# A change to a kernel

A Trainium2 kernel in Tile. Each change is traced through the code before it is run; then its result is given, and at the end why.

## The inputs

From the reference program:

~~~python
D_MODEL = 1024
BATCH = 1
SEQ = 512
DEPTH = 1
DEC_BATCH = 8
DEC_SEQ = 8
PAST_LEN = 256
PAGE_SIZE = 128
H_A = 8
HD_A = 64
W_A = H_A * HD_A
DECAY_LORA = 64
AAA_LORA = 64
GATE_LORA = 128
RWKV_SPLITS = [W_A, 2 * W_A, 3 * W_A, 3 * W_A + DECAY_LORA, 3 * W_A + DECAY_LORA + AAA_LORA]
RWKV_COLS = 3 * W_A + DECAY_LORA + AAA_LORA + GATE_LORA
H_B = 4
HD_B = 64
W_B = H_B * 2 * HD_B
DIFF_COLS = 3 * W_B
GATE_COLS = 2 * D_MODEL
N_COLS = RWKV_COLS + DIFF_COLS + GATE_COLS
D_FF = 4 * D_MODEL
Q_BLOCK = 128
NORM_EPS = 1e-6
GN_EPS = 64e-5
SUBLN_EPS = 1e-5
NEG = -1e30
kernel_name = "rwkv7_diffattn_gated_hybrid_step"
~~~

The reference program's inputs, by name, type and shape:

~~~text
x_prompt: float32 [1, 512, 1024]
x_sample: float32 [8, 8, 1024]
cache_k: float32 [1, 20, 128, 4, 128]
cache_v: float32 [1, 20, 128, 4, 128]
state_rwkv: float32 [1, 8, 8, 64, 64]
state_shift: float32 [1, 8, 1024]
page_table: int32 [8, 2]
w_in: float32 [1, 1024, 5376]
mu_shift: float32 [1, 1792]
w0: float32 [1, 512]
w2: float32 [1, 64, 512]
a0: float32 [1, 512]
a2: float32 [1, 64, 512]
g2: float32 [1, 128, 512]
k_k: float32 [1, 512]
k_a: float32 [1, 512]
r_k: float32 [1, 8, 64]
ln_x_w: float32 [1, 512]
ln_x_b: float32 [1, 512]
lam_q1: float32 [1, 64]
lam_k1: float32 [1, 64]
lam_q2: float32 [1, 64]
lam_k2: float32 [1, 64]
subln_g: float32 [1, 128]
w_br_a: float32 [1, 512, 1024]
w_br_b: float32 [1, 512, 1024]
w_out: float32 [1, 1024, 1024]
g_mix: float32 [1, 1024]
g_ffn: float32 [1, 1024]
w_up: float32 [1, 1024, 4096]
w_down: float32 [1, 4096, 1024]
g_final: float32 [1024]
~~~

## The kernel

This version passes the check below. Parts that the changes do not touch are left out, as marked.

~~~python
import math
from contextlib import ExitStack, contextmanager, nullcontext
import concourse.bass as bass
import concourse.tile as tile
from concourse import mybir
from concourse._compat import with_exitstack
F32 = mybir.dt.float32
F32R = mybir.dt.float32r
I32 = mybir.dt.int32
AF = mybir.ActivationFunctionType
ALU = mybir.AluOpType
AX = mybir.AxisListType
P = 128
D = 1024
KT = D // P
NPR = 512
NB = 8
NS = 64
NT = NPR + NS
NX = NT + NB
HA = 8
HB = 4
DFF = 4096
NCH = 9
KAPPA = 0.5 * math.exp(-0.5)
HALF = ((0, 288), (288, 288))
HALFX = ((0, 288), (288, 296))
V_MU, V_W0, V_A0, V_KK, V_KA, V_RK, V_LW, V_LB, V_GM, V_GF, V_GO, V_SUB, V_END = (
    0, 14, 18, 22, 26, 30, 34, 38, 42, 50, 58, 66, 67)
C_ID, C_OB, C_M, C_MS, C_LM, C_I32, C_HS, C_SEL, C_MB, C_CM, C_END = (
    0, 128, 256, 384, 512, 672, 704, 706, 738, 746, 748)
@with_exitstack
def tile_hybrid_step(ctx, tc, xT, xsT, ktab, vtab, s0T, ptab, w_in, vecs, w2a2, g2, lamv,
# ... lines 34 to 36 left out
    PE, VE, AE, GE = nc.tensor, nc.vector, nc.scalar, nc.gpsimd
    PS = bass.MemoryType.PSUM
    def pool(name, bufs=1, stack=ctx, **kw):
        return stack.enter_context(tc.tile_pool(name=name, bufs=bufs, **kw))
    def f32(ap):
        return ap.bitcast(F32)
    ring = {"job": 0}
    def act(out, in_, func=AF.Copy, **kw):
        ring["act"] = AE.activation(out=out, in_=in_, func=func, **kw)
    def tt(out, a, b, op, eng=None):
        ins = (eng or VE).tensor_tensor(out=out, in0=a, in1=b, op=op)
        if eng is None:
            ring["tt"] = ins
    def stt(out, a, s, b, op0, op1):
        VE.scalar_tensor_tensor(out=out, in0=a, scalar=s, in1=b, op0=op0, op1=op1)
    def ts(out, a, s1, op0, s2=None, op1=ALU.bypass, eng=None):
        (eng or VE).tensor_scalar(out=out, in0=a, scalar1=s1, scalar2=s2, op0=op0, op1=op1)
    def mm(out, lhsT, rhs, start=True, stop=True):
        ring["mm"] = PE.matmul(out=out, lhsT=lhsT, rhs=rhs, start=start, stop=stop)
        return ring["mm"]
    def tr(out, in_, idn):
        ring["mm"] = PE.transpose(out=out, in_=in_, identity=idn)
    def bc(ap, shape):
        return ap.broadcast_to(shape)
    FEED, LATE, FILL = -1000000, 500000, 1000000
    @contextmanager
    def prio(at):
        was, tc.cur_priority = tc.cur_priority, at
        yield
        tc.cur_priority = was
    MUL, ADD, SUB, MAX = ALU.mult, ALU.add, ALU.subtract, ALU.max
# ... lines 68 to 72 left out
    stat = pool("stat", 2)
    def bank(name):
        return psw.tile([P, 512], F32, tag="w", name=name)
    def tbank(name):
        return psc.tile([P, 512], F32, tag="t", name=name)
    def cbank(i, name):
        return (psy if i else psc).tile([P, 512], F32, tag=f"c{i}", name=name)
    vec = const.tile([P, V_END], F32, name="vec")
    nc.scalar.dma_start(out=vec, in_=vecs)
    c = const.tile([P, C_END], F32, name="cst_sb")
    nc.scalar.dma_start(out=c, in_=cst)
    ident = c[:, C_ID:C_ID + P]
    onesblk = c[:, C_OB:C_OB + P]
    ones1 = const.tile([P, 1], F32, name="ones1")
    VE.memset(ones1, 1.0)
    onesD = const.tile([P, 1], F32, name="onesD")
    VE.memset(onesD, 1.0 / D)
    warm = const.tile([P, 1], F32, name="warm")
    with prio(FEED - 1):
        act(warm, ones1)
    mhalf = const.tile([P, 20], F32, name="mhalf")
    GE.memset(mhalf, -0.5)
    onesP = const.tile([P, P], F32, name="onesP")
# ... lines 96 to 100 left out
    def v(i, n=1):
        return vec[:, i:i + n]
    def open_ring(stack, piece, bufs):
        ring.update(pool=pool(f"ring{piece}", bufs, stack=stack, reuse_waits="tile"), piece=piece)
    def load(src, kt, name):
        job = ring["job"] = ring["job"] + 1
        n = min(kt, ring["piece"])
        raws = []
        with prio(FEED + 1000 * job):
            for k0 in range(0, kt, n):
                raw = ring["pool"].tile([P, n, P], F32, tag="raw", name=f"raw_{name}_{k0}", bufs=3)
                ring["dma"] = nc.sync.dma_start(out=raw, in_=src[:, k0:k0 + n])
                raws.append(raw)
        return job, raws
    def stream(src, kt, xh, xl, spans, evac, name, raws=None, together=False, banks=None,
# ... lines 116 to 122 left out
        else:
            job, raws = raws or load(src, kt, name)
        def halve(i):
            raw = raws[i]
            with prio(FEED + 1000 * job + 100 if banks is None else FEED + 1001 + 40 * i + job):
                if keep:
                    hi, lo = (t[:, i * n:(i + 1) * n] for t in keep)
                elif banks is None or i == 0:
                    hi = ring["pool"].tile([P, n, P], F32R, tag="hi", name=f"hi_{name}_{i}")
                    lo = ring["pool"].tile([P, n, P], F32R, tag="lo", name=f"lo_{name}_{i}")
                else:
                    hi, lo = (zp.tile([P, NT], F32R, tag=f"Pt{job - 1}", name=f"{half}_{name}_{i}", bufs=2)[
# ... lines 135 to 141 left out
        pss = banks or [psd.tile([P, 512], F32, tag="d", name=f"ps_{name}_{i}") for i in range(len(spans))]
# ... lines 143 to 156 left out
    def finish(gen, at=None):
        n = 0
        if at is None:
            at = next(gen, None)
        while at is not None:
            with prio(FILL + at + n):
                at = next(gen, None)
            n += 1
    def dense(*args, **kw):
        finish(stream(*args, **kw))
    waiting = []
    def take(n):
        while waiting and n:
            if next(waiting[0], None) is None:
                waiting.pop(0)
            else:
                n -= 1
    def fill(n):
        with tc.issue_after(ring["mm"].ins):
            take(n)
    def settle(n):
        while len(waiting) > n:
            finish(waiting.pop(0))
    def colsum(out, src, sel, n):
        for t in range(5):
            m = min(P, NT - t * P)
            mm(out[:m, t * n:(t + 1) * n], src[:, t * P:t * P + m], sel)
    def rpow(dst, src, scale, eps):
        ts(dst, src, scale, MUL, eps, ADD)
        GE.tensor_tensor(out=dst, in0=dst, in1=mhalf[:dst.shape[0], :dst.shape[1]], op=ALU.pow)
    def spread(dst, r, name):
        for t in range(5):
            m = min(P, NT - t * P)
            pb = bank(f"pb_{name}_{t}")
            tr(pb[:, :m], bc(r[:m, t:t + 1], [m, P]), ident[:m, :m])
            act(dst[:, t * P:t * P + m], pb[:, :m])
    fin = ExitStack()
# ... lines 194 to 197 left out
    xh = xp.tile([P, KT, NX], F32R, name="xh")
    xl = xp.tile([P, KT, NX], F32R, name="xl")
    rc = pool("rc", stack=ph1)
    R1 = rc.tile([P, NX], F32, name="R1")
    oa_d = tc.dram_tile([HB, P, NT], F32, name="oa_d")
# ... lines 203 to 207 left out
    with tc.tile_pool(name="xin", bufs=2, reuse_waits="tile") as xin:
        xt = [xin.tile([P, NT], F32, name=f"x{k}", bufs=1) for k in range(KT)]
        xs_ = xin.tile([P, KT, NB], F32, name="xs", bufs=1)
        acc = xin.tile([P, NT], F32, name="acc", bufs=1)
# ... lines 212 to 214 left out
        for k in range(0, KT, 4):
            for j in range(3):
                with prio(FEED + 1000 + 10 * k + j):
                    name = f"raw_{'qkv'[j]}0_{k}"
                    if k == 0:
                        raw = ring["pool"].tile([P, 4, P], F32, tag="raw", name=name, bufs=3)
                    else:
                        raw = zw.tile([P, 1 + NX], F32, tag="z" if j else "tz", name=name,
                                      bufs=2 if j else 1)[:, :4 * P].rearrange("p (k w) -> p k w", k=4)
                    ring["dma"] = nc.sync.dma_start(out=raw, in_=w_in[14 + 4 * j][:, k:k + 4])
                    first[j][1].append(raw)
            with prio(FEED + 1005 + 10 * k):
                for i in range(max(k, 1), k + 4):
# ... lines 228 to 231 left out
        for k in range(KT):
            with prio(FEED + 1000 + 10 * k):
                act(xh[:, k, :NT], xt[k], scale=v(V_GM + k))
                stt(xl[:, k, :NT], xt[k], v(V_GM + k), f32(xh[:, k, :NT]), MUL, SUB)
        for k in range(KT):
            if k == 0:
                act(acc, xt[k], AF.Square)
            else:
                sq = xin.tile([P, NT], F32, name="sq")
                act(sq, xt[k], AF.Square)
                tt(acc, acc, sq, ADD)
        act(xh[:, :, NT:], xs_)
        tt(xl[:, :, NT:], xs_, f32(xh[:, :, NT:]), SUB)
        pst = tbank("pst1")
        with prio(FILL + 1155):
            colsum(pst, acc, ones1, 1)
    Pt = [None] * 14
    mu1 = rc.tile([P, 14], F32, name="mu1")
    ts(mu1, v(V_MU, 14), -1.0, MUL, 1.0, ADD, GE)
    hw0 = rc.tile([P, 8], F32, name="hw0")
    ts(hw0, v(V_W0, 8), 0.5, MUL, 0.0, ADD, GE)
    ka2 = rc.tile([P, 8], F32, name="ka2")
    ts(ka2[:, 0:4], v(V_KA, 4), 0.5, MUL, 0.0, ADD, GE)
    ts(ka2[:, 4:8], v(V_KA, 4), -0.5, MUL, 1.0, ADD, GE)
    wl = rc.tile([P, 512], F32, name="wl")
    al = rc.tile([P, 512], F32, name="al")
    GE.memset(wl[64:128], 0.0)
    GE.memset(al[0:64], 0.0)
    wg = rc.tile([P, 512], F32, name="wg")
    reset = rc.tile([P, NT], F32, name="reset")
    GE.memset(reset, 1.0)
    GE.memset(reset[:, 0:NPR:64], 0.0)
    GE.memset(reset[:, NPR::8], 0.0)
    attn = ExitStack()
    ap = pool("ap", stack=attn, reuse_waits="tile")
    qT = ap.tile([P, HB, NT], F32, name="qT")
    kT = ap.tile([P, HB, NT], F32, name="kT")
    vtok = ap.tile([P, 5, HB, P], F32, name="vtok")
    def ev_mul(dst):
        def f(ps, t0, n):
            tt(dst[:, t0:t0 + n], ps, R1[:, t0:t0 + n], MUL)
        return f
    def ev_late(dst):
        def f(ps, t0, n):
            act(dst[:, t0:t0 + n], ps)
        return f
    def heads(h, src, dst, name, banks=None):
        return stream(src, KT, xh, xl, HALF, (ev_mul if banks is None else ev_late)(dst), f"{name}{h}",
                      raws=first["qkv".index(name)] if banks else None, together=bool(banks), banks=banks)
    def qkv(h):
        vT = ap.tile([P, NT], F32, tag="vT", name=f"vT{h}", bufs=2)
# ... lines 283 to 286 left out
        else:
            two = lambda f: [f(0), f(1)]
            banks = (two(lambda i: psd.tile([P, 512], F32, tag="d", name=f"ps_q0_{i}")),
                     two(lambda i: bank(f"ps_k0_{i}")),
                     two(lambda i: cbank(i, f"ps_v0_{i}")))
            gens = [heads(h, *a, banks=b) for a, b in zip(three, banks)]
            at = 0
# ... lines 294 to 304 left out
            r1 = stat.tile([P, 5], F32, tag="r", name="r1")
            sums = stat.tile([P, 5], F32, tag="s", name="s1")
            VE.memset(sums, 1.0)
            VE.tensor_copy(out=sums[:, 0:4], in_=pst[:, 0:4])
            VE.tensor_copy(out=sums[:64, 4:5], in_=pst[:64, 4:5])
            rpow(r1, sums, 1.0 / D, 1e-6)
            VE.memset(R1[:, NT:], 1.0)
            with prio(FILL + 4030):
                spread(R1, r1, "R1")
# ... lines 314 to 316 left out
        nc.gpsimd.dma_start(out=vTo[h], in_=vT)
        pv = bank(f"pv{h}")
        for t in range(4):
            tr(pv[:, t * P:(t + 1) * P], vT[:, t * P:(t + 1) * P], ident)
        act(vtok[:, 0:4, h], pv.rearrange("p (t e) -> p t e", t=4))
        pv = bank(f"pvs{h}")
        tr(pv[:, :P], vT[:, NT - P:], ident)
        act(vtok[:64, 4, h], pv[64:, :P])
    qkv(0)
    behind = ring["dma"]
    shs = ap.tile([P, KT, 9], F32, name="shs")
    for k in range(KT):
        x9 = stat.tile([P, 9], F32, tag="x9", name=f"x9_{k}")
        tt(x9[:, 0:1], f32(xh[:, k, 511:512]), f32(xl[:, k, 511:512]), ADD, GE)
        tt(x9[:, 1:9], f32(xh[:, k, NPR + 7:NT:8]), f32(xl[:, k, NPR + 7:NT:8]), ADD, GE)
        tt(shs[:, k, 0:1], x9[:, 0:1], R1[:, 511:512], MUL, GE)
        tt(shs[:, k, 1:9], x9[:, 1:9], R1[:, NPR + 7:NT:8], MUL, GE)
    nc.gpsimd.dma_start(out=sh, in_=shs)
    bp = ap.tile([P, HB, 512], F32, name="bp")
    bs = ap.tile([P, 768], F32, name="bs")
    lv = ap.tile([64, 4], F32, name="lv")
    pti = ap.tile([1, 16], I32, name="pti")
    with tc.issue_after(behind.ins):
        nc.sync.dma_start(out=pti, in_=ptab)
        nc.sync.dma_start(out=lv, in_=lamv)
# ... lines 342 to 346 left out
    def shifted(i):
        z = zw.tile([P, 1 + NX], F32, tag="z", name=f"Z{i}")
        GE.memset(z[:, 0:1], 0.0)
        def f(ps, t0, n):
            tt(z[:, 1 + t0:1 + t0 + n], ps, R1[:, t0:t0 + n], MUL)
        yield from stream(w_in[i], KT, xh, xl, HALFX, f, f"z{i}")
        tz = zw.tile([P, 1 + NX], F32, tag="tz", name=f"tz{i}", bufs=1)
        act(tz, z, scale=v(V_MU + i))
        p = zp.tile([P, NT], F32, tag=f"P{i}" if i >= 12 else f"Pt{i // 4}", name=f"P{i}", bufs=1 if i >= 12 else 2)
        m1 = mu1[:, i:i + 1]
        stt(p[:, :NPR], z[:, 1:1 + NPR], m1, tz[:, 0:NPR], MUL, ADD)
        s3 = lambda a, o: a[:, o:o + NS].rearrange("p (b t) -> p b t", b=NB)
        stt(s3(p, NPR)[:, :, 1:], s3(z, 1 + NPR)[:, :, 1:], m1, s3(tz, 1 + NPR)[:, :, :7], MUL, ADD)
        stt(p[:, NPR::8], z[:, 1 + NPR:1 + NT:8], m1, tz[:, 1 + NT:], MUL, ADD)
        Pt[i] = p
    def zs(hp):
        return [shifted(i) for i in (hp, 4 + hp, 8 + hp)]
    def gate(g):
        gg = gs.tile([P, NT], F32, tag="gg", name=f"gg{g}")
        def ev(ps, t0, n):
            tt(gg[:, t0:t0 + n], ps, R1[:, t0:t0 + n], MUL)
            act(gg[:, t0:t0 + n], gg[:, t0:t0 + n], AF.Tanh, scale=0.5)
        yield from stream(w_in[26 + g], KT, xh, xl, HALF, ev, f"g{g}")
        nc.sync.dma_start(out=gt_d[g], in_=gg)
    def ob_halves():
        hi, lo = [], []
        for h in range(HB):
            o_ = rt.tile([P, NT], F32, tag="T", name=f"ob{h}", bufs=6)
            nc.sync.dma_start(out=o_, in_=ob_d[h])
            for half, lst in enumerate((hi, lo)):
                i = 2 * h + half
                if i < 6:
                    t = zp.tile([P, NT], F32R, tag=f"Pt{i // 2}", name=f"obh{i}", bufs=2)
                else:
                    t = zw.tile([P, 1 + NX], F32R, tag="z", name=f"obh{i}")
# ... lines 382 to 386 left out
    def branch_b(d):
        if not ob:
            ob.extend(ob_halves())
        gg = rt.tile([P, NT], F32, tag="T", name=f"gb{d}", bufs=6)
        nc.sync.dma_start(out=gg, in_=gt_d[KT + d])
        def ev(ps, t0, n):
            stt(gg[:, t0:t0 + n], gg[:, t0:t0 + n], 1.0, ps, ADD, MUL)
        yield from stream(w_brb[d], HB, ob[0], ob[1], HALF, ev, f"brb_{d}")
        nc.sync.dma_start(out=gt_d[KT + d], in_=gg)
    lpr = ap.tile([64, 2], F32, name="lpr")
# ... lines 397 to 399 left out
    le = ap.tile([P, 2], F32, name="le")
    act(le, pl[:, 0:2], AF.Exp)
    nlam = ap.tile([P, 1], F32, name="nlam")
    tt(nlam, le[:, 1:2], le[:, 0:1], SUB)
    ts(nlam, nlam, 0.2, SUB)
    cw = ap.tile([P, 1], F32, name="cw")
    stt(cw, c[:, C_CM + 1:C_CM + 2], nlam, c[:, C_CM:C_CM + 1], MUL, ADD)
    subg = ap.tile([P, 1], F32, name="subg")
# ... lines 408 to 424 left out
    kl = ap.tile([P, 2, NPR], F32R, name="kl")
    for cc in range(2):
        GE.memset(kl[64 - 64 * cc:128 - 64 * cc, cc].bitcast(F32), 0.0)
    def stacks(h):
        qs = ap.tile([P, 2, NPR], F32R, tag="qs", name=f"qs{h}", bufs=1)
        ks = ap.tile([P, 2, NPR], F32R, tag="ks", name=f"ks{h}", bufs=1)
        for cc in range(2):
            own, oth = slice(64 * cc, 64 * cc + 64), slice(64 - 64 * cc, 128 - 64 * cc)
            q, k = qT[own, h, :NPR], kT[own, h, :NPR]
            act(qs[own, cc], q)
            tt(qs[oth, cc], q, f32(qs[own, cc]), SUB)
            act(ks[own, cc], k)
            act(ks[oth, cc], k)
            tt(kl[own, cc], k, f32(ks[own, cc]), SUB)
        return qs, ks
    def prompt(h, qb, ot, ss, qs, ks):
        L = P * (qb + 1)
        sc = ap.tile([P, 2, 512], F32, tag="sc", name=f"sc{h}{qb}", bufs=3)
# ... lines 443 to 448 left out
        nmx = stat.tile([P, 2], F32, tag="nmx", name=f"nmx{h}{qb}", bufs=4)
        VE.tensor_reduce(out=nmx, in_=sc[:, :, :L], axis=AX.X, op=MAX, negate=True)
        z = stat.tile([P, 2], F32, tag="z", name=f"z{h}{qb}", bufs=4)
# ... lines 452 to 454 left out
        rz = stat.tile([P, 2], F32, tag="rz", name=f"rz{h}{qb}", bufs=4)
        VE.reciprocal(out=rz, in_=z)
# ... lines 457 to 462 left out
        attnT = ap.tile([P, 512], F32, tag="attnT", name=f"attnT{h}{qb}", bufs=3)
# ... lines 464 to 470 left out
        junk = ap.tile([P, P], F32, tag="junk", name=f"junk{h}{qb}", bufs=1)
# ... lines 472 to 474 left out
        rr = stat.tile([P, 4], F32, tag="rr", name=f"rr{h}")
# ... lines 476 to 483 left out
        obh = ap.tile([P, 512], F32, tag="obh", name=f"obh{h}", bufs=2)
        act(obh, pt, scale=subg)
        nc.gpsimd.dma_start(out=ob_d[h, :, :NPR], in_=obh)
    qbd = ap.tile([P, NB, HB, 32], F32, name="qbd")
    GE.memset(qbd, 0.0)
    osT = ap.tile([P, NB, HB, 8], F32, name="osT")
    scs = [ap.tile([P, 384], F32, name=f"scs{i}") for i in range(2)]
# ... lines 491 to 494 left out
    def pages(b, keys):
        lst = []
        with tc.issue_after(behind.ins):
# ... lines 498 to 500 left out
            for j in range(2):
                tg = "vp" if not keys else "vT" if j else "kp"
                t = ap.tile([P, NT if tg == "vT" else HB * P], F32, tag=tg, name=f"{'vk'[keys]}p{b}{j}",
                            bufs=2 if keys else 4)[:, :HB * P]
                nc.sync.dma_start(out=t, in_=(ktab if keys else vtab)[bass.ds(pgs[b][j], 1)].rearrange(
                    "o p t -> p (o t)"))
                lst.append(t.rearrange("p (h t) -> p h t", h=HB))
        return lst
    early = {}
    def sample(b):
        kps = early.pop(b, None) or pages(b, True)
        if b + 1 < NB:
            early[b + 1] = pages(b + 1, True)
        vps = pages(b, False)
        pss = cbank(b % 2, f"psb{b}")
        quads = [(h, slice(32 * h, 32 * h + 32)) for h in range(HB)]
        for h, o in quads:
            mm(pss[o, P:2 * P], qbd[:, b, h], kps[1][:, h])
        with tc.issue_after(ring["mm"].ins):
            for h, o in quads:
                mm(pss[o, 0:P], qbd[:, b, h], kps[0][:, h])
            for h, o in quads:
                mm(pss[o, 256:320], qbd[:, b, h], kT[:, h, NPR:])
        sc = scs[b % 2]
        stt(sc[:, :256], pss[:, :256], 0.125, bs[:, :256], MUL, ADD)
        stt(sc[:, 256:320], pss[:, 256:320], 0.125, bs[:, 256 + 64 * b:320 + 64 * b], MUL, ADD)
        nmx = stat.tile([P, 1], F32, tag="nms", name=f"nms{b}")
        VE.tensor_reduce(out=nmx, in_=sc[:, :320], axis=AX.X, op=MAX, negate=True)
        z = stat.tile([P, 1], F32, tag="zs", name=f"zs{b}")
        act(sc[:, :320], sc[:, :320], AF.Exp, bias=nmx, accum_out=z)
        rz = stat.tile([P, 1], F32, tag="rzs", name=f"rzs{b}")
        VE.reciprocal(out=rz, in_=z)
        tt(rz, rz, cw, MUL)
        yield 1
        pt = bank(f"pts{b}")
        for j in range(3):
            tr(pt[:, j * P:(j + 1) * P], sc[:, j * P:(j + 1) * P], ident)
        pT = ap.tile([P, 3, P], F32, tag="pT", name=f"pT{b}", bufs=2)
        act(pT, pt[:, :384].rearrange("p (j r) -> p j r", j=3))
        yield 1
        po = bank(f"pos{b}")
        for j in range(3):
            for h, o in quads:
                mm(po[o, :P], pT[:, j, o], vps[j][:, h] if j < 2 else vtok[:, 4, h],
                   start=(j == 0), stop=(j == 2))
        orw = ap.tile([P, P], F32, tag="orw", name=f"orw{b}", bufs=2)
        act(orw, po[:, :P], scale=rz)
        yield 1
        pq = bank(f"pq{b}")
        mm(pq[:, :32], orw, c[:, C_SEL:C_SEL + 32])
        act(osT[:, b], pq[:, :32].rearrange("p (h q) -> p h q", h=HB))
    for h in range(HB):
        if h:
            qkv(h)
        for cc in range(2):
            GE.tensor_copy(
                out=qbd[64 * cc:64 * cc + 64, :, h, 8 * cc:8 * cc + 8],
                in_=qT[64 * cc:64 * cc + 64, h, NPR:].rearrange("p (b q) -> p b q", b=NB))
        ot = ap.tile([P, 4, P], F32, tag="ot", name=f"ot{h}", bufs=2)
        ss = stat.tile([P, 4], F32, tag="ss", name=f"ss{h}")
# ... lines 561 to 574 left out
    act(sg, sg, AF.Tanh, scale=0.5)
    ts(sg, sg, 0.5, MUL, 0.5, ADD)
    waiting += zs(1)
    osf = osT.rearrange("p b h q -> p (b h q)")
    sqs = ap.tile([P, 3, P], F32, tag="pT", name="sqs", bufs=2)[:, :2].rearrange("p a t -> p (a t)")
    obs = ap.tile([P, HB, NS], F32, name="obs")
    act(sqs, osf, AF.Square)
    pss = bank("psq")
    for t in range(2):
        mm(pss[:, t:t + 1], sqs[:, t * P:(t + 1) * P], ones1)
    while Pt[8] is None:
        fill(4)
    fill(8)
    rs = stat.tile([P, 2], F32, tag="rss", name="rss")
    VE.tensor_copy(out=rs, in_=pss[:, 0:2])
    rpow(rs, rs, 1.0 / P, 1e-5)
    for t in range(2):
        pb = bank(f"pbs{t}")
        tr(pb[:, :P], bc(rs[:, t:t + 1], [P, P]), ident)
        for h in range(HB):
            stt(obs[:, h, 32 * t:32 * t + 32].rearrange("p (b q) -> p b q", b=4),
                osT[:, 4 * t:4 * t + 4, h], subg,
                pb[:, :P].rearrange("p (b h q) -> p b h q", b=4, h=HB)[:, :, h], MUL, MUL)
    nc.gpsimd.dma_start(out=ob_d.rearrange("h p t -> p h t")[:, :, NPR:], in_=obs)
    attn.close()
    rk = ExitStack()
    rb_ = pool("rb_", 2, stack=rk, reuse_waits="tile")
    rt = pool("rt", 2, stack=rk, reuse_waits="tile")
    def ch(a):
        return a.rearrange("p (c t) -> p c t", t=64)
    def m3(ap_, n):
        q, w = ap_.shape
        return ap_.rearrange("p (o w) -> p o w", o=1).broadcast_to([q, n, w])
    toks = (0, P, 2 * P, 3 * P, NT - P)
    def two_chunks(name, src):
        for o, cs in ((0, ((0, 0, 8), (1, 1, 8))), (7 * 64, ((1, 8, 9),))):
            ps = bank(f"{name}_{o}")
            for i in range(1 if o else 4):
                tr(ps[:, i * P:(i + 1) * P], src[:, o + i * P:o + (i + 1) * P], ident)
            yield cs, ps
    pair = {}
    halves = [(par, slice(64 * par, 64 * par + 64)) for par in range(2)]
    def rwkv(hp):
        e = hp % 2
        own = pair.setdefault(hp // 2, {})
        hs = slice(hp * P, (hp + 1) * P)
        r, k, vv = Pt[hp], Pt[4 + hp], Pt[8 + hp]
        def tmp(tag, bufs=1):
            return rt.tile([P, NT], F32, tag="T", name=f"{tag}_{hp}", bufs=6)
        sq = tmp("sq")
        act(sq, k, AF.Square, scale=v(V_KK + hp))
        pn = bank(f"pn{hp}")
        for t, o in enumerate(toks):
            mm(pn[:, 2 * t:2 * t + 2], sq[:, o:o + P], c[:, C_HS:C_HS + 2])
        (fill if hp != 2 else take)(8)
        nr = stat.tile([P, 10], F32, tag="nr", name=f"nr{hp}")
        ts(nr, pn[:, 0:10], 1e-24, MAX)
        GE.tensor_tensor(out=nr, in0=nr, in1=mhalf[:, :10], op=ALU.pow)
        nb = rt.tile([P, 5, P], F32, tag="G", name=f"nb{hp}", bufs=3)
        own["nb"] = GE.tensor_copy(out=nb.rearrange("p t (a d) -> p (t a) d", a=2),
                       in_=nr.rearrange("p (a o) -> p a o", o=1).broadcast_to([P, 10, 64]))
        u = tmp("u")
        aa = tmp("aa")
        for t0, n in HALF:
            pw = bank(f"pw{hp}{t0}")
            mm(pw[:, :n], wl[:, hs], Pt[12][:, t0:t0 + n])
            act(u[:, t0:t0 + n], pw[:, :n], AF.Tanh, scale=0.5, bias=hw0[:, hp:hp + 1])
            pa = bank(f"pa{hp}{t0}")
            mm(pa[:, :n], al[:, hs], Pt[12][:, t0:t0 + n])
            act(aa[:, t0:t0 + n], pa[:, :n], AF.Tanh, scale=0.5, bias=hw0[:, 4 + hp:5 + hp])
        (fill if hp != 2 else take)(8)
        ts(u, u, 1.0, ADD)
        cum = tmp("cum")
        VE.tensor_tensor_scan(out=cum, data0=reset, data1=u, initial=0.0, op0=MUL, op1=ADD)
        pe = tmp("pe")
        act(pe, cum, AF.Exp, scale=-KAPPA)
        pc = rb_.tile([P, 16], F32, tag="pc", name=f"pc{hp}", bufs=4)
        VE.tensor_copy(out=pc[:, 0:8], in_=pe[:, 63:NPR:64])
        VE.tensor_copy(out=pc[:, 8:16], in_=pe[:, NPR + 7::8])
        pinv = tmp("pinv")
        act(pinv, cum, AF.Exp, scale=KAPPA)
        tt(cum, cum, u, SUB)
        pm = u
        act(pm, cum, AF.Exp, scale=-KAPPA)
        kk = sq
        pk, pks = bank(f"pk{hp}"), bank(f"pks{hp}")
        for t in range(4):
            tr(pk[:, t * P:(t + 1) * P], nb[:, t], ident)
        tr(pks[:, :P], nb[:, 4], ident)
        stt(kk[:, :NPR], k[:, :NPR], v(V_KK + hp), pk, MUL, MUL)
        pk = pks
        stt(kk[:, NPR:], k[:, NPR:], v(V_KK + hp), pk[:, 64:P], MUL, MUL)
        k2 = tmp("k2")
        act(k2, aa, AF.Identity, scale=ka2[:, hp:hp + 1], bias=ka2[:, 4 + hp:5 + hp])
        tt(k2, k2, k, MUL)
        rkp = tmp("rkp")
        stt(rkp, r, v(V_RK + hp), k2, MUL, MUL)
        bv = rb_.tile([P, NT], F32, tag="bv", name=f"bv{hp}", bufs=4)
        for t0, n in HALF:
            pbn = bank(f"pbn{hp}{t0}")
            mm(pbn[:, :n], onesblk, rkp[:, t0:t0 + n])
            tt(bv[:, t0:t0 + n], pbn[:, :n], vv[:, t0:t0 + n], MUL)
        KB = rt.tile([P, NCH, 2, 64], F32, tag="KB", name=f"KB{hp}", bufs=1)
        stt(aa, aa, 1.0, kk, ADD, MUL)
        ST = []
        for par, rows in halves:
            stt(KB[rows, :, par], ch(aa)[rows], 0.5, ch(pinv)[rows], MUL, MUL)
            tt(KB[rows, :, 1 - par], ch(k2)[rows], ch(pinv)[rows], MUL)
            st = rb_.tile([P, NCH, 2, 64], F32, tag=f"ST{par}", name=f"ST{par}_{hp}")
            stt(st[rows, :, 0], ch(kk)[rows], -1.0, ch(pm)[rows], MUL, MUL)
            tt(st[rows, :, 1], ch(r)[rows], ch(pe)[rows], MUL)
            ST.append(st)
        KBc = [KB[:, ci].rearrange("p a t -> p (a t)") for ci in range(NCH)]
        ABR = rb_.tile([P, NCH, 2, 64], F32, tag="ABR", name=f"ABR{hp}")
        for c0, cn, mk in ((0, 4, C_M), (4, 4, C_M), (8, 1, C_MS)):
            pAs = [bank(f"pA{hp}{d}{c0}") for d in range(2)]
            for i in range(cn):
                for d, pA in enumerate(pAs):
                    for par, rows in halves:
                        mm(pA[halves[par ^ d][1], i * P:(i + 1) * P], KB[rows, c0 + i, par ^ d], ST[par][rows, c0 + i])
            v3, f2 = ((lambda a: a[:, :cn * P].rearrange("p (c w) -> p c w", c=cn)),
                      (lambda a: a[:, c0:c0 + cn].rearrange("p c a t -> p c (a t)")))
            tt(f2(ABR), v3(pAs[0]), m3(c[:, mk:mk + P], cn), MUL)
            for par in range(2):
                oth = halves[1 - par][1]
                tt(f2(ST[par])[oth], v3(pAs[1])[oth], m3(c[oth, mk:mk + P], cn), MUL)
        yield
        if e == 0:
            own["SVU"] = rb_.tile([P, NCH, 2, 2, 64], F32, tag="SVU", name=f"SVU{hp}", bufs=1)
        SVU = own["SVU"][:, :, e]
        for cs, pV in two_chunks(f"pV{hp}", vv):
            for a, c0, c1 in cs:
                src = pV[64 * a:64 * a + 64].rearrange("p (c w) -> p c w", w=P)[:, :(c1 - c0 + 1) // 2]
                act(SVU[64:128, c0:c1:2, 0], src[:, :, 0:64])
                act(SVU[0:64, c0:c1:2, 1], src[:, :, 64:128])
        if hp >= 2:
            fill(8)
        KBt = rb_.tile([P, NCH, 2, 64], F32, tag="KBt", name=f"KBt{hp}")
        for c0, cn in ((0, 4), (4, 4), (8, 1)):
            pK = bank(f"pK{hp}{c0}")
            for i in range(cn):
                tr(pK[:, i * P:(i + 1) * P], KBc[c0 + i], ident)
            act(KBt[:, c0:c0 + cn].rearrange("p c a t -> p (c a t)"), pK[:, :cn * P])
        s0 = rt.tile([P, NB, 64], F32, tag="s0", name=f"s0_{hp}")
        nc.sync.dma_start(out=s0, in_=s0T[hp])
        (fill if hp == 3 else take)(8)
        pI = bank(f"pI{hp}")
        for b in range(NB):
            for par, rows in halves:
                mm(pI[rows, b * 16:b * 16 + 16].rearrange("p (a t) -> p a t", a=2),
                   s0[rows, b], ST[par][rows, 8, :, 8 * b:8 * b + 8])
        for par in range(2):
            rows = slice(64 * par, 64 * par + 64)
            for a in range(2):
                act(ST[par][rows, 8, a].rearrange("p (b t) -> p b t", b=NB),
                    pI[rows, 0:P].rearrange("p (b a t) -> p b a t", b=NB, a=2)[:, :, a])
            with tc.issue_after(own["nb"].ins) if hp < 2 else nullcontext():
                GE.tensor_copy(out=SVU[rows, 8, par], in_=c[rows, C_ID + 64 * par:C_ID + 64 * par + 64])
                GE.memset(SVU[rows, 0, par], 0.0)
        yield
        DT = rt.tile([P, NCH, 32], F32, tag="DT", name=f"DT{hp}")
        for g in range(4):
            gs = slice(32 * g, 32 * g + 32)
            act(DT[gs], ABR[gs, :, 0, 32 * (g % 2):32 * (g % 2) + 32])
        Y = rt.tile([P, NCH, 32], F32, tag="Y", name=f"Y{hp}", bufs=2)
        X = rt.tile([P, NCH, 32], F32, tag="X", name=f"X{hp}", bufs=2)
        tt(Y, DT, m3(c[:, C_LM:C_LM + 32], NCH), MUL)
        tt(Y, Y, m3(c[:, C_I32:C_I32 + 32], NCH), ADD)
        VE.transpose(out=X, in_=Y)
        def blocks(ps, lhs, rhs, n):
            for ci in range(n):
                for g in range(4):
                    gs = slice(32 * g, 32 * g + 32)
                    last = mm(ps[gs, ci * 32:ci * 32 + 32], lhs[gs, ci], rhs[gs, ci])
            with tc.issue_after(last.ins):
                take(9)
            return ps[:, :n * 32].rearrange("p (c s) -> p c s", c=n)
        with tc.issue_after(ring["mm"].ins):
            take(1)
        for l in range(1, 5):
            n = NCH if l < 3 else 8
            DM = rt.tile([P, NCH, 32], F32, tag="DM", name=f"DM{hp}_{l}")
            tt(DM[:, :n], DT[:, :n], m3(c[:, C_LM + 32 * l:C_LM + 32 * l + 32], n), MUL)
            W = rt.tile([P, NCH, 32], F32, tag="W", name=f"W{hp}_{l}")
            act(W[:, :n], blocks(tbank(f"pW{hp}{l}"), DM, X, n))
            tt(X[:, :n], X[:, :n], blocks(tbank(f"pZ{hp}{l}"), Y, W, n), ADD)
            VE.transpose(out=Y[:, :n], in_=X[:, :n])
        TT = rb_.tile([P, NCH, 64], F32, tag="TT", name=f"TT{hp}")
        pW = tbank(f"pWc{hp}")
        W = rt.tile([P, NCH, 32], F32, tag="W", name=f"Wc{hp}")
        quads = [(slice(64 * par, 64 * par + 32), slice(64 * par + 32, 64 * par + 64)) for par in range(2)]
        for ci in range(8):
            for b0, b1 in quads:
                mm(pW[b1, ci * 32:ci * 32 + 32], ABR[b0, ci, 0, 32:64], X[b0, ci])
        for b0, b1 in quads:
            act(W[b1, :8], pW[b1, :256].rearrange("p (c s) -> p c s", c=8))
# ... lines 771 to 774 left out
        for b0, b1 in quads:
            act(TT[b0, :8, 32:64], pC[b0, :256].rearrange("p (c s) -> p c s", c=8))
            act(TT[b0, :, 0:32], Y[b0])
            act(TT[b1, :, 32:64], Y[b1])
            with tc.issue_after(own["nb"].ins) if hp < 2 else nullcontext():
                GE.memset(TT[b0, 8:, 32:64], 0.0)
                GE.memset(TT[b1, :, 0:32], 0.0)
        own[e] = ST, KBt, TT, ABR, pc
        yield
        pF = bank(f"pF{hp}")
        vms = []
        for par in range(2):
            vm = rt.tile([P, NB, 64], F32, tag="G", bufs=3, name=f"vm{hp}{par}")
            tt(vm, m3(SVU[:, 8, par], NB),
               c[:, C_MB:C_MB + NB].rearrange("p (b o) -> p b o", o=1).broadcast_to([P, NB, 64]), MUL, GE)
            vms.append(vm)
        for par, rows in halves:
            mm(pF[rows], KBt[:, 8, par], vms[par].rearrange("p b i -> p (b i)"))
        sn = s0
        tt(sn, s0, pF.rearrange("p (b i) -> p b i", b=NB), ADD)
        tt(sn, sn, pc[:, 8:16].rearrange("p (b o) -> p b o", o=1).broadcast_to([P, NB, 64]), MUL)
        nc.gpsimd.dma_start(out=Ss[hp], in_=sn)
        yield
        y = own["y"][:, e]
        mean = stat.tile([P, NCH], F32, tag="mean", name=f"mean{hp}")
        VE.tensor_reduce(out=mean, in_=y, axis=AX.X, op=ADD)
        ts(mean, mean, 1.0 / 64, MUL)
        b9 = lambda a: a.rearrange("p (c o) -> p c o", o=1).broadcast_to([P, NCH, 64])
        tt(y, y, b9(mean), SUB)
        y2 = (rt.tile([P, NCH, 64], F32, tag="G", bufs=3, name=f"y2{hp}") if hp < 2 else
              rt.tile([P, NT], F32, tag="T", bufs=6, name=f"y2{hp}").rearrange("p (c d) -> p c d", c=NCH))
        act(y2, y, AF.Square)
        var = stat.tile([P, NCH], F32, tag="var", name=f"var{hp}")
        VE.tensor_reduce(out=var, in_=y2, axis=AX.X, op=ADD)
        rpow(var, var, 1.0 / 64, 64e-5)
        yield
        tt(y, y, b9(var), MUL)
        oa = rt.tile([P, NT], F32, tag="G", bufs=3, name=f"oa{hp}")
        if hp >= 2:
            half_rows(hp)
        for cs, pT_ in two_chunks(f"pTy{hp}", y.rearrange("p c t -> p (c t)")):
            for a, c0, c1 in cs:
                src = pT_[64 * a:64 * a + 64].rearrange("p (c w) -> p c w", w=P)[:, :(c1 - c0 + 1) // 2]
                for par, rows in halves:
                    act(ch(oa)[rows, c0:c1:2], src[:, :, 64 * par:64 * par + 64])
        ts(oa, oa, v(V_LW + hp), MUL, v(V_LB + hp), ADD)
        tt(oa, oa, bv, ADD)
        if hp >= 2:
            fill(14)
        for t0, n in HALF:
            pg = bank(f"pg{hp}{t0}")
            mm(pg[:, :n], wg[:, hs], sg[:, t0:t0 + n])
            tt(oa[:, t0:t0 + n], oa[:, t0:t0 + n], pg[:, :n], MUL)
# ... lines 828 to 832 left out
    def half_rows(hp):
        oab[hp] = rb_.tile([P, 2, NT], F32R, tag=f"ST{hp % 2}", name=f"oab{hp}")
    def split(dst, src, t0, n):
        act(dst[:, 0, t0:t0 + n], src[:, t0:t0 + n])
        tt(dst[:, 1, t0:t0 + n], src[:, t0:t0 + n], f32(dst[:, 0, t0:t0 + n]), SUB)
    def chain(pr):
        own = pair[pr]
        SVU = own["SVU"]
        y = own["y"] = rt.tile([P, 2, NCH, 64], F32, tag="y", name=f"y{pr}", bufs=1)
        S = None
        def part(ps, j):
            return ps[:, P * j:P * j + P].rearrange("p (e i) -> p e i", e=2)
        def each(ps, f, first=False):
            lead = None
            for e in (1, 0):
                for par, rows in reversed(halves):
                    lhs, rhs = f(e, par, rows)
                    with tc.issue_after(lead.ins) if lead else nullcontext():
                        ring["mm"] = PE.matmul(out=ps[rows, e], lhsT=lhs, rhs=rhs, start=first and e == 1,
                                               stop=True, skip_group_check=True)
                    lead = lead or ring["mm"]
        def entry(ps, ci):
            for a in (1, 0):
                each(part(ps, a), lambda e, par, rows: (own[e][0][par][:, ci, a], SVU[:, ci, e, par]), a == 1)
            R = rt.tile([P, 2, 64], F32, tag="R", name=f"R{pr}{ci}", bufs=3)
            VE.tensor_copy(out=R, in_=part(ps, 0))
            return R
        def solve(ps, ci, R):
            each(part(ps, 2), lambda e, par, rows: (own[e][2][rows, ci], R[rows, e]))
        def solved(ps, ci):
            VE.tensor_copy(out=SVU[0:64, ci, :, 0], in_=part(ps, 2)[0:64])
            act(SVU[64:128, ci, :, 1], part(ps, 2)[64:128])
        def leave(ps, ci):
            each(part(ps, 1), lambda e, par, rows: (own[e][3][rows, ci, 1], SVU[rows, ci, e, par]))
            act(y[:, :, ci], part(ps, 1))
        owed = []
        for ci in range(8):
            here = [(cbank(ci % 2, f"pch{pr}{ci}"), ci)]
            R = entry(*here[0])
            if ci == 1:
                with tc.issue_after(ring["mm"].ins):
                    here.append((bank(f"pch{pr}8"), 8))
                    R8 = entry(*here[1])
            solve(*here[0], R)
            if ci == 1:
                with tc.issue_after(ring["mm"].ins):
                    solve(*here[1], R8)
            with tc.issue_after(ring["mm"].ins):
                for x in owed:
                    leave(*x)
# ... lines 883 to 885 left out
            pS = part(here[0][0], 3)
            each(pS, lambda e, par, rows: (own[e][1][:, ci, par], SVU[:, ci, e, par]))
            S2 = rt.tile([P, 2, 64], F32, tag="S", name=f"S{pr}{ci}", bufs=3)
            if S is None:
                VE.tensor_copy(out=S2, in_=pS)
            else:
                for e in range(2):
                    stt(S2[:, e], S[:, e], own[e][4][:, ci - 1:ci], pS[:, e], MUL, ADD)
            for e in range(2):
# ... lines 895 to 898 left out
                else:
                    So = rt.tile([P, 64], F32, tag="So", name=f"So{pr}{e}")
                    ts(So, S2[:, e], pc, MUL)
                    nc.gpsimd.dma_start(out=Sp[2 * pr + e], in_=So)
            S = S2
# ... lines 904 to 907 left out
    def run(*stages):
        for hp in stages:
            while Pt[8 + hp] is None:
                take(2)
            next(gens[hp], None)
# ... lines 913 to 933 left out
    for hp in range(2, 4):
# ... lines 935 to 937 left out
    for hp in range(2):
        o_ = rt.tile([P, NT], F32, tag="T", name=f"oa{hp}", bufs=6)
# ... lines 940 to 945 left out
    mh = mp.tile([P, KT, NT], F32R, name="mh")
    ml = mp.tile([P, KT, NT], F32R, name="ml")
    for d in range(KT):
        g = []
        for i in range(2):
            gg = rt.tile([P, NT], F32, tag="T", name=f"g{i}_{d}", bufs=6)
            nc.sync.dma_start(out=gg, in_=gt_d[KT * i + d])
            g.append(gg)
        def ev(ps, t0, n, d=d, g=g):
            a, b = (x[:, t0:t0 + n] for x in g)
            stt(a, a, 1.0, ps, ADD, MUL)
            tt(a, a, b, ADD)
            act(mh[:, d, t0:t0 + n], a, scale=0.5)
            stt(ml[:, d, t0:t0 + n], a, 0.5, f32(mh[:, d, t0:t0 + n]), MUL, SUB)
# ... lines 960 to 963 left out
    BLK = ("b11", "b21", "b22", "t1", "t2", "t3", "t4")
    hb = {n: fp.tile([P, 2, 4, 288], F32R, tag=f"h_{n}", name=f"h_{n}", bufs=1) for n in BLK}
    ya = fp.tile([P, KT, NT], F32, name="ya")
    R2 = fp.tile([P, NT], F32, name="R2")
    M2 = fp.tile([P, NT], F32, name="M2")
    acc = fp.tile([P, NT], F32, name="acc2")
    sp_ = pool("sp", 4, stack=ctx, reuse_waits="tile")
    wt_ = pool("wt", 2, stack=fin, side="right", reuse_waits="tile")
    def put(n, k, src):
        act(hb[n][:, 0, k], src)
        tt(hb[n][:, 1, k], src, f32(hb[n][:, 0, k]), SUB)
    hfs = {}
    for i, d in enumerate((0, 4, 1, 5, 2, 6, 3, 7)):
        xr = wt_.tile([P, NT], F32, tag="xr", name=f"xr{d}")
        with prio(FEED + 1000 * (ring["job"] + 1) - 1):
            nc.sync.dma_start(out=xr, in_=xT[:, d])
        hf = hfs[d] = wt_.tile([P, NT], F32, tag="hf", name=f"hf{d}", bufs=3)
        k = d % 4
        def ev(ps, t0, n, d=d, k=k, xr=xr, hf=hf):
# ... lines 983 to 985 left out
            if d < 4:
                if t0 == 0:
                    put("b11", k, h)
                else:
                    t1 = wt_.tile([P, 288], F32, tag="t", name=f"t1_{k}", bufs=4)
# ... lines 991 to 993 left out
            elif t0:
                for n, x, y in (("t2", h, hfs["t1", k]), ("t3", h, hfs[k][:, 288:])):
                    t = hfs[n] = wt_.tile([P, 288], F32, tag="t", name=f"{n}_{k}", bufs=4)
# ... lines 997 to 999 left out
            else:
                put("b21", k, h)
                t4 = wt_.tile([P, 288], F32, tag="t", name=f"t4_{k}", bufs=4)
# ... lines 1003 to 1014 left out
    LAST = ((0, 320), (320, 256))
# ... lines 1016 to 1020 left out
    def up_pair(f1):
        f2 = f1 + 1
        for f in (f1, f2):
            qs[f] = hq_pool.tile([P, 2, NT], F32R, tag="q", name=f"q{f}")
        with prio(FEED + 1000 * (ring["job"] + 1)):
            rows = [sp_.tile([P, 2, 4, P], F32, tag="raw", name=f"a{f}", bufs=3) for f in (f1, f2)]
# ... lines 1027 to 1029 left out
        s12, s34 = (sp_.tile([P, 2, 4, P], F32, tag="s", name=f"s{i}_{f1}", bufs=2) for i in (12, 34))
        def halve(x, two, after):
            pl = sp_ if two else ring["pool"]
            shape = [P, 2, 4, P] if two else [P, 4, P]
            hi, lo = (pl.tile(shape, F32R, tag=t + "2" * two, name=f"{t}{after}_{f1}", bufs=3)
                      for t in ("hi", "lo"))
            with prio(FEED + 1000 * (ring["job"] + after) + 100):
                act(hi, x)
                tt(lo, x, f32(hi), SUB)
            return [(hi[:, i], lo[:, i]) for i in range(2)] if two else (hi, lo)
# ... lines 1040 to 1049 left out
        def e(n):
            return ft.tile([P, LAST[0][1]], F32, tag=n[0], name=f"{n}_{f1}", bufs=4 if n[0] == "c" else 1)[:, :288]
        def product(lhs, blk, ps, start, stop):
            job = ring["job"] = ring["job"] + 1
            i = 0
            skip = not (start and stop)
            for k in range(4):
                for l, h in ((lhs[0], 0), (lhs[0], 1), (lhs[1], 0)):
                    with prio(FILL + 1000 * job + i):
                        ring["mm"] = PE.matmul(out=ps[:, :288], lhsT=l[:, k], rhs=hb[blk][:, h, k],
                                               start=start and i == 0, stop=i == 11,
                                               skip_group_check=skip)
                    i += 1
            return prio(FEED + 1000 * job + 200)
        def out(f, half, c, r=None):
            sp = slice(288 * half, 288 * half + 288)
            r = c if r is None else r
            act(r, c, AF.Relu)
            act(r, r, AF.Square)
            act(qs[f][:, 0, sp], r)
            tt(qs[f][:, 1, sp], r, f32(qs[f][:, 0, sp]), SUB)
# ... lines 1071 to 1096 left out
    def down(c, ds):
        q, half = divmod(c, 2)
        his, los = ([qs[4 * c + k][:, i] for k in range(4)] for i in range(2))
        for d in ds:
            if c == 0:
                with prio(FEED + 1000 * ring["job"] + 150):
                    tt(ya[:, d], ya[:, d], M2, MUL)
            def ev(ps, t0, n, d=d):
                o = ya[:, d, t0:t0 + n]
                tt(o, o, ps, ADD)
            dense(w_down[q, d][:, 4 * half:4 * half + 4], 4, his, los, HALF, ev, f"dn{c}{d}")
    for ch in range(8):
# ... lines 1109 to 1123 left out
    rows = []
    for d, n in enumerate((None, "t1", "b11", "t2", "b21", "t3", "b22", "t4")):
        if n:
            t = fp.tile([P, 2, 4, 288], F32R, tag=f"h_{n}", name=f"w3_{d}", bufs=1)
            t = t.rearrange("p i k t -> p (i k t)")
            rows.append([t[:, D * i:D * i + D].rearrange("p (k w) -> p k w", k=KT) for i in range(2)])
        else:
            rows.append([sp_.tile([P, 2, 4, P], F32R, tag=h, name=f"{h}w3", bufs=3).rearrange("p i k w -> p (i k) w")
                         for h in ("hi2", "lo2")])
    qh, ql = ([qs[24 + k][:, i] for k in range(KT)] for i in range(2))
    two = []
    for t0, n in LAST:
        span, last = slice(t0, t0 + n), []
        for d in range(KT):
            def ev(ps, t0, n, d=d):
                o = ya[:, d, span]
                r = ft.tile([P, LAST[0][1]], F32, tag="c", name=f"fin{d}{t0}", bufs=4)
# ... lines 1141 to 1145 left out
                else:
                    sq = ft.tile([P, LAST[0][1]], F32, tag="c", name=f"sqf{d}{t0}", bufs=4)
# ... lines 1148 to 1172 left out
        tiles = [(t, min(P, n - t)) for t in range(0, n, P)]
        sums = stat.tile([P, 5], F32, tag="s", name=f"s3{t0}")
# ... lines 1175 to 1188 left out
        r3 = stat.tile([P, 5], F32, tag="r", name=f"r3{t0}")
        w = slice(0, len(tiles))
        GE.tensor_tensor(out=r3[:, w], in0=sums[:, w], in1=mhalf[:, w], op=ALU.pow)
# ... lines 1192 to 1195 left out
        R3 = ft.tile([P, LAST[0][1]], F32, tag="R3", name=f"R3{t0}")
# ... lines 1197 to 1221 left out
        same = (s32 >> (l + 1)) == (t32 >> (l + 1))
# ... lines 1223 to 1226 left out
    row = np.arange(P)
    rh, rc, rq = row // 32, (row % 32) // 8, row % 8
# ... lines 1229 to 1280 left out
_OUTS = [('yT', (P, KT, NT)), ('kTo', (P, HB, NT)), ('vTo', (HB, P, NT)), ('Sp', (4, P, 64)),
# ... lines 1282 to 1296 left out
def kernel(**inputs):
# ... lines 1298 to 1301 left out
    for name, a in _pack(inputs).items():
        arrays[f"in_{name}_dram"] = a
        args.append(nc.dram_tensor(f"in_{name}_dram", a.shape, mybir.dt.from_np(a.dtype),
                                   kind="ExternalInput").ap())
    for name, shape in _OUTS:
        args.append(nc.dram_tensor(f"out_{name}_dram", shape, F32, kind="ExternalOutput").ap())
# ... lines 1308 to 1312 left out
~~~

## The check

Each version is built for the chip and then run in the instruction-level simulator with its race detector on. The run must end, and the outputs must be finite and agree with the reference within bounds. A version can fail by a data race, a semaphore race, a deadlock, NaN or inf, wrong values, a read of memory that it has not written, or a refusal by the build. The simulator fills memory that was never written with NaN and refuses most reads of bytes that still belong to an earlier tile. Tile gives a tile its slot at its first write; tiles of one tag take their slots in the order in which the code first writes them, while other ready work may be reordered; a deadlock over slots is found when the kernel is built. The race detector takes semaphore waits and drains, with what follows from them, as order. Queue order serves between TensorE's matmuls and transposes, except in the row-tile case below; on another engine it does not order a compute instruction's write after an earlier compute instruction's read, whatever the distance. It also counts as data races, when nothing orders them, two engines on one PSUM bank and 32-partition quadrant, reads included; two matmuls from different row tiles of one tiling mode into one bank and quadrant; and two Pool instructions in which different Q7 cores both read or both write the same 16 partitions, the cores being counted from each operand's start partition. A wait on an engine's compute instruction covers its earlier compute instructions. Most reads of SBUF or PSUM bytes last written under another tensor's name are refused, padding included.

## Change 1, to the kernel above

~~~diff
--- before.py
+++ after.py
@@ -686,18 +686,34 @@
             ST.append(st)
         KBc = [KB[:, ci].rearrange("p a t -> p (a t)") for ci in range(NCH)]
         ABR = rb_.tile([P, NCH, 2, 64], F32, tag="ABR", name=f"ABR{hp}")
-        for c0, cn, mk in ((0, 4, C_M), (4, 4, C_M), (8, 1, C_MS)):
-            pAs = [bank(f"pA{hp}{d}{c0}") for d in range(2)]
-            for i in range(cn):
-                for d, pA in enumerate(pAs):
-                    for par, rows in halves:
-                        mm(pA[halves[par ^ d][1], i * P:(i + 1) * P], KB[rows, c0 + i, par ^ d], ST[par][rows, c0 + i])
-            v3, f2 = ((lambda a: a[:, :cn * P].rearrange("p (c w) -> p c w", c=cn)),
-                      (lambda a: a[:, c0:c0 + cn].rearrange("p c a t -> p c (a t)")))
-            tt(f2(ABR), v3(pAs[0]), m3(c[:, mk:mk + P], cn), MUL)
-            for par in range(2):
-                oth = halves[1 - par][1]
-                tt(f2(ST[par])[oth], v3(pAs[1])[oth], m3(c[oth, mk:mk + P], cn), MUL)
+        at4 = [bank(f"pA{hp}{d}0") for d in range(2)]
+        at8 = bank(f"pA{hp}8")
+        for group in (((0, 4, C_M),), ((8, 1, C_MS), (4, 4, C_M))):
+            own_, oth_ = [], []
+            lead = None
+            for c0, cn, mk in group:
+                ps = ([at8[:, d * P:(d + 1) * P] for d in range(2)] if c0 == 8 else at4 if c0 == 0 else
+                      [bank(f"pA{hp}{d}4") for d in range(2)])
+                todo = [(i, d, par) for i in range(cn) for d in range(2) for par in (1, 0)]
+                if lead is None:
+                    todo.insert(0, todo.pop(2))
+                for i, d, par in todo:
+                    rows = halves[par][1]
+                    with tc.issue_after(lead.ins) if lead else nullcontext():
+                        last = mm(ps[d][halves[par ^ d][1], i * P:(i + 1) * P], KB[rows, c0 + i, par ^ d],
+                                  ST[par][rows, c0 + i])
+                    lead = lead or last
+                v3 = [x[:, :cn * P].rearrange("p (c w) -> p c w", c=cn) for x in ps]
+                own_.append((c0, cn, mk, v3[0]))
+                oth_.append((c0, cn, mk, v3[1]))
+            def f2(a, c0, cn):
+                return a[:, c0:c0 + cn].rearrange("p c a t -> p c (a t)")
+            for c0, cn, mk, x in own_:
+                tt(f2(ABR, c0, cn), x, m3(c[:, mk:mk + P], cn), MUL)
+            for c0, cn, mk, x in oth_:
+                for par in range(2):
+                    oth = halves[1 - par][1]
+                    tt(f2(ST[par], c0, cn)[oth], x[oth], m3(c[oth, mk:mk + P], cn), MUL)
         yield
         if e == 0:
             own["SVU"] = rb_.tile([P, NCH, 2, 2, 64], F32, tag="SVU", name=f"SVU{hp}", bufs=1)
~~~

### Trace

1. The diff has one hunk, in `rwkv`.
- Banks: `at4` (two tiles) and `at8` (one tile) of tag "w" in `psw` are declared first; chunks 4..7 take two more tiles inside the loop.
- Chunk order becomes 0..3, then 8, then 4..7, in two groups.
- Chunk 8 puts d=0 in `at8[:, 0:128]` and d=1 in `at8[:, 128:256]`, one bank instead of two.
- Matmul order comes from `todo`, with `issue_after(lead.ins)` edges.
- The `tt` evacuations into `ABR` and `ST[par]` move to the end of each group.

2. Row tile and output of each matmul. `KB[rows, c0 + i, par ^ d]` is 64 partitions by 64 columns, `ST[par][rows, c0 + i]` is 64 partitions by 128 elements. The row tile is `halves[par]`, the output partitions are `halves[par ^ d]`.
- (d=0, par=0): row tile 0, partitions 0..63 (quadrants 0, 1).
- (d=0, par=1): row tile 64, partitions 64..127 (quadrants 2, 3).
- (d=1, par=0): row tile 0, partitions 64..127.
- (d=1, par=1): row tile 64, partitions 0..63.
All four use the same 64 by 64 tiling.

3. The lead. For cn=4, `todo` starts (0,0,1), (0,0,0), (0,1,1), (0,1,0). `todo.pop(2)` takes (0,1,1) and moves it to the front. For chunk 8, cn=1, the list has four entries and becomes (0,1,1), (0,0,1), (0,0,0), (0,1,0). For c0=4, `lead` is already set, so the list keeps its order and has 16 entries. No entry is lost or doubled; index 2 is in range in both cases.

4. Group 1, chunks 0..3. Do two row tiles meet in a bank and quadrant? `at4[0]` (d=0): quadrants 0, 1 are written only by row tile 0, quadrants 2, 3 only by row tile 64. `at4[1]` (d=1): quadrants 0, 1 only by row tile 64, quadrants 2, 3 only by row tile 0. Columns run i*128, from 0..127 at i=0 through 256..383 at i=2 to 384..511 at i=3, inside the 512 of a bank. Each quadrant of each bank has a single row tile, so `at4 = [bank(...) for d in range(2)]` closes this. The two tiles `bank(f"pA{hp}{d}4")` have the same layout for chunks 4..7.

5. Group 2, chunk 8. Here `ps = [at8[:, d * P:(d + 1) * P] for d in range(2)]`, and `at8` is one [128, 512] fp32 tile, 2 KiB per partition, one bank. In traced order:
- m1 (d=1, par=1): row tile 64, partitions 0..63, columns 128..255.
- m2 (d=0, par=1): row tile 64, partitions 64..127, columns 0..127.
- m3 (d=0, par=0): row tile 0, partitions 0..63, columns 0..127.
- m4 (d=1, par=0): row tile 0, partitions 64..127, columns 128..255.
Quadrants 0, 1 get m1 from row tile 64 and m3 from row tile 0. Quadrants 2, 3 get m2 from row tile 64 and m4 from row tile 0. Before the change the two values of d had separate banks, which kept these pairs apart.

6. Does anything order m1 before m3, or m2 before m4? `tc.issue_after(lead.ins)` adds a queue-order edge only, no semaphore. Tile gives two TensorE writes into one bank of one tile queue order only, and the check does not accept queue order across row tiles of one tiling mode in one bank and quadrant. The Trainium skill, in "PSUM — Partial Sum Buffer", states that different row tiles cannot use one bank at the same time, that software has to synchronise them, and that a different address in the same bank and quadrant still collides. The disjoint columns therefore do not help.

7. Could an indirect wait close it? m3 would need a wait on an instruction of another engine that itself waited on m1 or a later matmul. m3 reads `KB[0:64, 8, 0]` and `ST[0][0:64, 8]`, written by VectorE before any of these matmuls, and later VectorE writes to `ST[0]` come from group 1: `tt(f2(ST[par], c0, cn)[oth], ...)` at chunks 0..3. Those wait on group-1 matmuls, not on m1. m4 reads `KB[0:64, 8, 1]` and the same `ST[0]` slice. The slot wait for `at8` is attached to its first writer and covers the previous tenant only. The `tt` reads of `at8` are traced after all four matmuls, so they follow m1..m4 and cannot stand between them. The `issue_after` edges do not keep other matmuls out from between m1 and m3, but the only waits m3 and m4 carry lead back to work before m1. An unrelated matmul scheduled in between with a fortunate wait chain is the one escape, and no printed line asks for it. Both pairs are unordered, first at hp=0.

8. Slots of tag "w". The depth of `psw` is set in lines left out (68 to 72). Group 1 holds 2 tiles. Group 2 holds 3: `at8` is first written by m1, then the two c0=4 tiles. Must all three be live together? The readers are traced as `ABR` from `at8` d=0, `ABR` from the c0=4 d=0 tile, `ST` from `at8` d=1, `ST` from the c0=4 d=1 tile. The `ST` write for chunk 8 goes to the `oth` partitions, which no matmul here reads as `rows`; the c0=4 matmuls read `ST[par][rows, 4..7]`. If Tile tracks these regions apart, `at8` can be freed early; if it tracks whole tiles, that write waits for all 16 matmuls and three slots are needed. With the depth unprinted, a build deadlock is possible at a depth of 2 and cannot be shown. First writes follow code order: `at4[1]`, `at4[0]`, `at8`, then the c0=4 pair.

9. Values. Every `mm` has `start=True, stop=True`, so nothing accumulates, and clearing the bank's written-bits leaves the data of the other columns in place. `v3` takes `x[:, :128]` of each 128-column slice of `at8`. All 128 partitions of both slices are written by m1..m4 before `tt` reads them, so no unwritten PSUM is read. The masks are unchanged: `C_MS` for chunk 8, `C_M` otherwise. The arithmetic matches the old loop.

10. Evacuation. All readers are VectorE `tt` with one PSUM input and one SBUF input, which is legal, and no second reading engine touches these banks. Both `at8` slices belong to one tile, whose same-bank pairs of TensorE and VectorE are serialised by Tile. The `ST[par][oth]` writes cover chunks 0..8 once each for both `par`, as `entry` needs.

11. Weighing. A slot deadlock would be met first, at the build, but rests on an unprinted pool depth and is only possible. The conflict in `at8` follows from the printed lines: row tiles 0 and 64 write the same bank and quadrants with queue order alone between them. The forecast is a data race reported at the chunk-8 matmuls of hp=0.

Verdict before the run: it fails with a data race (chance of passing: 7 in 100).

### Result

The version failed with a data race.

~~~text
PsumBankConflict: PSUM bank conflict (core 0): PE WRITE(pA08_2825) and the earlier PE WRITE(pA08_2825) both use PSUM bank 3, partitions 0-31, and nothing orders them: the earlier instruction is PE instruction #1400 and engine PE is only synchronized with PE instructions through #1361. PSUM collision: two Tensor Engine matmuls from different row tiles (stationary operands at SBUF partitions 64 and 0, tiling mode 64x64) write the same PSUM bank quadrant (partitions 0-63 and 0-63) without ordering. The PE array runs different row tiles of one tiling mode concurrently; on trn2 this is NRT error 1004 (PSUM_COLLISION) at 4 or more fp32 columns per matmul and silently wrong sums at 1-2 columns.
Prior Instruction I-2845 :  PE Matmult out=[dt.float32@pA08_2825_set+128:[[512, 64], [1, 128]]] in=[dt.float32@ST1_0_2819_set+74752:[[1152, 64], [1, 128]], dt.float32@KB0_2810_set+74752:[[1152, 64], [1, 64]]] start_tensor_calc=True stop_tensor_calc=True tile_size=(64, 64) tile_position=(64, 0) 
Current Instruction I-2847 :  PE Matmult out=[dt.float32@pA08_2825_set:[[512, 64], [1, 128]]] in=[dt.float32@ST0_0_2814_set+1024:[[1152, 64], [1, 128]], dt.float32@KB0_2810_set+1024:[[1152, 64], [1, 64]]] start_tensor_calc=True stop_tensor_calc=True tile_size=(64, 64) tile_position=(0, 0) 
~~~

## Trying a fix

Steps 5 and 6 found this. I-2845 is m1 (row tile 64, offset 128), I-2847 is m3 (row tile 0, offset 0), both in `pA08_2825`, which is `at8`; PE is synchronized only through #1361, before #1400. The repair must order the two row tiles while keeping the single bank.

~~~diff
--- before.py
+++ after.py
@@ -689,4 +689,6 @@
         at4 = [bank(f"pA{hp}{d}0") for d in range(2)]
         at8 = bank(f"pA{hp}8")
+        def f2(a, c0, cn):
+            return a[:, c0:c0 + cn].rearrange("p c a t -> p c (a t)")
         for group in (((0, 4, C_M),), ((8, 1, C_MS), (4, 4, C_M))):
             own_, oth_ = [], []
@@ -695,4 +697,5 @@
                 ps = ([at8[:, d * P:(d + 1) * P] for d in range(2)] if c0 == 8 else at4 if c0 == 0 else
                       [bank(f"pA{hp}{d}4") for d in range(2)])
+                v3 = [x[:, :cn * P].rearrange("p (c w) -> p c w", c=cn) for x in ps]
                 todo = [(i, d, par) for i in range(cn) for d in range(2) for par in (1, 0)]
                 if lead is None:
@@ -704,13 +707,14 @@
                                   ST[par][rows, c0 + i])
                     lead = lead or last
-                v3 = [x[:, :cn * P].rearrange("p (c w) -> p c w", c=cn) for x in ps]
-                own_.append((c0, cn, mk, v3[0]))
-                oth_.append((c0, cn, mk, v3[1]))
-            def f2(a, c0, cn):
-                return a[:, c0:c0 + cn].rearrange("p c a t -> p c (a t)")
-            for c0, cn, mk, x in own_:
-                tt(f2(ABR, c0, cn), x, m3(c[:, mk:mk + P], cn), MUL)
-            for c0, cn, mk, x in oth_:
-                for par in range(2):
+                    if c0 == 8 and (d, par) == (0, 1):
+                        low, high = halves[0][1], halves[1][1]
+                        tt(f2(ST[1], c0, cn)[low], v3[1][low], m3(c[low, mk:mk + P], cn), MUL)
+                        tt(f2(ABR, c0, cn)[high], v3[0][high], m3(c[high, mk:mk + P], cn), MUL)
+                own_.append((c0, cn, mk, v3[0], halves[0][1] if c0 == 8 else slice(0, P)))
+                oth_.append((c0, cn, mk, v3[1], (0,) if c0 == 8 else (0, 1)))
+            for c0, cn, mk, x, part_ in own_:
+                tt(f2(ABR, c0, cn)[part_], x[part_], m3(c[part_, mk:mk + P], cn), MUL)
+            for c0, cn, mk, x, pars in oth_:
+                for par in pars:
                     oth = halves[1 - par][1]
                     tt(f2(ST[par], c0, cn)[oth], x[oth], m3(c[oth, mk:mk + P], cn), MUL)
~~~

After m1 and m2, VectorE reads their halves of `at8`. Tile must make m3 and m4 wait for those reads, since they touch the same bank, so row tile 64 finishes before row tile 0 starts there. The bank count stays the same, and every element of chunk 8 is still evacuated once. The remaining risks are tracking of disjoint columns, which `chain` already relies on in its banks, and a hidden second fault from the new matmul order. Chance of passing: 84 in 100.

The patched version passed the check.

The run confirms that the two VectorE reads of `at8` between the row tiles bring the missing order, with the values in bounds; it was not run on a chip. The patch cures the fault and keeps one bank for chunk 8. It gives up reading all of chunk 8 after its four matmuls: m3 and m4 now follow those reads, and four `tt` calls replace three, an `ST[1]` one ahead of `ABR`.

## Why change 1 failed

The deciding rule is in the message and in the Trainium skill, "PSUM — Partial Sum Buffer": different row tiles of one tiling mode may not write one bank and quadrant unordered, disjoint columns included. Before the change `pAs` held one bank per `d`, so each quadrant of a bank saw one row tile.

A chip would meet this fault too: the same page gives error 1004 at 4 or more fp32 columns, and these matmuls write 128 (not run on a chip).

The trace in hindsight. Steps 5 and 6 decided it, and the conflict came at hp=0, as step 7 forecast.

Step 7 left an escape through an unrelated wait chain; the message closes it for m1 and m3. Its second pair, m2 and m4, is not named in the message; by the code it is the same conflict. Step 8 rested on the unprinted depth of `psw`; the failing version built and ran, so no slot deadlock exists in it. The values in step 9 were not reached there; the patched version, with the same operands and masks, passed.

To carry over. When a change packs matmul outputs from separate PSUM banks into one tile, list for each 32-partition quadrant the start partition of every writer's stationary operand. Two different row tiles of one tiling mode in one quadrant of a bank need separate banks or quadrants, or an order that rests on a wait or an explicit drain, such as the VectorE reads that the patch puts between them; `issue_after` and disjoint columns do not serve.
